# A change to a kernel

A Trainium2 kernel in Tile. Each change is traced through the code before it is run; then its result is given, and at the end why.

## The inputs

From the reference program:

~~~python
D_MODEL = 1024
BATCH = 1
SEQ = 512
DEPTH = 1
CHUNK = 64
EPS = 1e-6
LRU_WIDTH = D_MODEL
LRU_HEADS = 8
LRU_HEAD_DIM = LRU_WIDTH // LRU_HEADS
LRU_CONV = 4
LRU_C = 8.0
CONV_WIDTH = D_MODEL
CONV_GROUPS = 8
CONV_K = 3
N_BRANCHES = 2
IN_COLS = 2 * LRU_WIDTH + 3 * CONV_WIDTH + N_BRANCHES * D_MODEL
PEER_HEADS = 8
PEER_NKEYS = 128
PEER_N = PEER_NKEYS * PEER_NKEYS
PEER_DKEY = 256
PEER_HALF = PEER_DKEY // 2
PEER_TOPK = 16
PEER_BLOCK = 128
kernel_name = "hybrid_rglru_shortconv_peer"
_drawn_inputs = setup_inputs
def setup_inputs(seed: int = 0) -> dict:
    key = jax.random.key(seed)
    ks = jax.random.split(key, 20)
    f = jnp.float32
    L = DEPTH
    def nrm(k, shape, scale):
        return jax.random.normal(k, shape, f) * scale
    x = nrm(ks[0], (BATCH, SEQ, D_MODEL), 1.0)
    norm1_g = 1.0 + nrm(ks[1], (L, D_MODEL), 0.02)
    w_in = nrm(ks[2], (L, D_MODEL, IN_COLS), D_MODEL ** -0.5)
    conv_a_w = nrm(ks[3], (L, LRU_CONV, LRU_WIDTH), LRU_CONV ** -0.5)
    conv_a_b = nrm(ks[4], (L, LRU_WIDTH), 0.01)
    w_a = nrm(ks[5], (L, LRU_HEADS, LRU_HEAD_DIM, LRU_HEAD_DIM), LRU_HEAD_DIM ** -0.5)
    b_a = nrm(ks[6], (L, LRU_WIDTH), 0.01)
    w_x = nrm(ks[7], (L, LRU_HEADS, LRU_HEAD_DIM, LRU_HEAD_DIM), LRU_HEAD_DIM ** -0.5)
    b_x = nrm(ks[8], (L, LRU_WIDTH), 0.01)
    a_init = jax.random.uniform(ks[9], (L, LRU_WIDTH), f, 0.9, 0.999)
    sig = a_init ** (1.0 / LRU_C)
    lru_lambda = jnp.log(sig) - jnp.log1p(-sig)
    conv_b_w = nrm(ks[10], (L, CONV_K, CONV_WIDTH), CONV_K ** -0.5)
    w_out = nrm(ks[11], (L, D_MODEL, D_MODEL), D_MODEL ** -0.5)
    norm2_g = 1.0 + nrm(ks[12], (L, D_MODEL), 0.02)
    peer_wq = nrm(ks[13], (L, D_MODEL, PEER_HEADS * PEER_DKEY), D_MODEL ** -0.5)
    peer_subkeys = nrm(ks[14], (L, PEER_HEADS, 2, PEER_NKEYS, PEER_HALF), PEER_HALF ** -0.5)
    peer_u = nrm(ks[15], (L, PEER_N, D_MODEL), D_MODEL ** -0.5)
    peer_v = nrm(ks[16], (L, PEER_N, D_MODEL), PEER_HEADS ** -0.5)
    final_g = 1.0 + nrm(ks[17], (D_MODEL,), 0.02)
    return {"x": x, "norm1_g": norm1_g, "w_in": w_in, "conv_a_w": conv_a_w, "conv_a_b": conv_a_b,
            "w_a": w_a, "b_a": b_a, "w_x": w_x, "b_x": b_x, "lru_lambda": lru_lambda,
            "conv_b_w": conv_b_w, "w_out": w_out, "norm2_g": norm2_g, "peer_wq": peer_wq,
            "peer_subkeys": peer_subkeys, "peer_u": peer_u, "peer_v": peer_v, "final_g": final_g}
def setup_inputs(seed=0):
    import zlib
    import numpy as np
    out = dict(_drawn_inputs(seed))
    spreads = {}
    factors = {'b_a': 51.297, 'b_x': 38.198, 'final_g': 8.238}
    for name, (base, spread) in spreads.items():
        noise = np.random.default_rng([zlib.crc32(name.encode()), seed]).standard_normal(out[name].shape)
        drawn = base * np.exp(spread * noise) if base else spread * noise
        out[name] = __import__('jax').numpy.asarray(drawn.astype(out[name].dtype))
    for name, factor in factors.items():
        out[name] = (out[name] * factor).astype(out[name].dtype)
    return out
~~~

## The kernel

This version passes the check below.

~~~python
from contextlib import ExitStack, contextmanager
import concourse.bass as bass
import concourse.tile as tile
from concourse import mybir
from concourse.masks import make_identity
from concourse._compat import with_exitstack
F32 = mybir.dt.float32
F32R = mybir.dt.float32r
F16 = mybir.dt.float16
I32 = mybir.dt.int32
U32 = mybir.dt.uint32
AF = mybir.ActivationFunctionType
ALU = mybir.AluOpType
AX = mybir.AxisListType
P = 128
S = 512
D = 1024
KD = D // P
NTT = S // P
HEADS = 8
TOPK = 16
NKEY = 128
NDT = NTT - 1
TD = NDT * P
EPS = 1e-6
LRU_C = 8.0
GSC = 16384.0
NEG = -3.0e38
CROWS = [16 // (a + 1) for a in range(16)]
NC = sum(CROWS)
CGROUPS = [(0, 1, 16), (1, 1, 8), (2, 1, 5), (3, 1, 4), (4, 1, 3), (5, 3, 2), (8, 8, 1)]
OC = 8
AHEAD = 6
SPILL = 54
OB = 2
HST = (0, 0, 0, 0) + (1,) * 13 + (1, 1, 1, 1, 1, 1)
HB = (6, 6, 8)
HPRE = 2
HPRO = 2
HPRO2 = 1
GSTEP = (1, 0)
OPOOL = ()
SB = 3
RB = 7
GTAIL = 0.5
LATE = 2
GLEFT = 3
GR = 3
TWO = ("xa", "xc", "cv", "hh", "yb", "gga", "sma")
@with_exitstack
def tile_block(ctx: ExitStack, tc: tile.TileContext, x, w_in, vecs, w_ax, w_out, n2row, w_q, skT,
               uT, u_tab, v_tab, frow, out, dbg=None):
    nc = tc.nc
    sync, act, dve, pool, pe = nc.sync, nc.scalar, nc.vector, nc.gpsimd, nc.tensor
    const = ctx.enter_context(tc.tile_pool(name="const", bufs=1))
    strm = ctx.enter_context(tc.tile_pool(name="strm", bufs=1))
    ps = ctx.enter_context(tc.tile_pool(name="ps", bufs=1, space=bass.MemoryType.PSUM))
    dram = ctx.enter_context(tc.tile_pool(name="dram", bufs=1, space=bass.MemoryType.DRAM))
    def ps_a(name):
        return ps.tile([P, 512], F32, tag="a", name=name, bufs=2)
    def ps_b(name):
        return ps.tile([P, 512], F32, tag="b", name=name, bufs=6)
    ident = const.tile([P, P], F32, name="ident")
    make_identity(nc, ident)
    vec = const.tile([P, 13, KD], F32, name="vec")
    one = const.tile([P, 1], F32, name="one")
    dve.memset(one, 1.0)
    act.activation(one, one, AF.Sqrt)
    x2d = dram.tile([NTT, P, D], F32, name="x2d")
    def dump(name, ap):
        if dbg is not None and name in dbg:
            sync.dma_start(dbg[name], ap)
    def load(src, name, nsub=None):
        raw = strm.tile([P, D], F32, tag="raw", name=f"raw_{name}", bufs=RB)
        dst = raw if nsub is None else raw.rearrange("p (a b) -> p a b", a=nsub)
        sync.dma_start(dst, src)
        return raw
    def split(raw, name, lo_eng):
        hi = strm.tile([P, D], F32R, tag="hi", name=f"hi_{name}", bufs=SB)
        lo = strm.tile([P, D], F32R, tag="lo", name=f"lo_{name}", bufs=SB)
        act.activation(hi, raw, AF.Copy)
        lo_eng.tensor_tensor(lo, raw, hi, op=ALU.subtract)
        return hi, lo
    def load_split(src, name, lo_eng, nsub=None):
        return split(load(src, name, nsub), name, lo_eng)
    def sumsq(src, dst, pl, name):
        junk = pl.tile([P, D], F32, tag="junk", name=f"nj_{name}", bufs=1)
        act.activation(junk[:, :src.shape[1]], src, AF.Square, accum_out=dst)
    def rstd_of(ss, pl, name):
        n = ss.shape[1]
        ms, y, w = [pl.tile([P, n], F32, tag=f"nst{n}{m}", name=f"nst{m}_{name}", bufs=2) for m in range(3)]
        dve.tensor_scalar(ms, ss, 1.0 / D, EPS, op0=ALU.mult, op1=ALU.add)
        act.activation(y, ms, AF.Sqrt)
        dve.reciprocal(y, y)
        dve.tensor_tensor(w, y, y, op=ALU.mult)
        dve.tensor_tensor(w, w, ms, op=ALU.mult)
        dve.tensor_scalar(w, w, -0.5, 1.5, op0=ALU.mult, op1=ALU.add)
        dve.tensor_tensor(y, y, w, op=ALU.mult)
        return y
    def norm_scale(pl, rs, name):
        xns = []
        xa_ = pl.tile([P, NTT, D], F32, tag="mh", name=name, bufs=1)
        for t in range(NTT):
            xn = xa_[:, t, :]
            if t % 2 == 0:
                dve.tensor_scalar(xn, xs[t], rs[:, t:t + 1], None, op0=ALU.mult)
            else:
                act.activation(xn, xs[t], AF.Copy, scale=rs[:, t:t + 1])
            xns.append(xn)
        return xns
    def transpose_split(srcs, g_row, hi, lo, name):
        n = len(srcs) * P
        pts = [(ps_a if k < 2 else ps_b)(f"pt_{name}_{k}") for k in range(KD)]
        for t, s_ in enumerate(srcs):
            for k in range(KD):
                pe.transpose(pts[k][:, t * P:(t + 1) * P], s_[:, k * P:(k + 1) * P], ident)
        for k in range(KD):
            g = vec[:, g_row, k:k + 1]
            act.activation(hi[:, k, :], pts[k][:, :n], AF.Copy, scale=g)
            dve.scalar_tensor_tensor(lo[:, k, :], pts[k][:, :n], g, hi[:, k, :], op0=ALU.mult, op1=ALU.subtract)
    def mm3(pt, wh, wl, xh, xl, ks, start=True, stop=True):
        n = len(ks)
        for m, k in enumerate(ks):
            pe.matmul(pt, wh(k), xh(k), start=start and m == 0, stop=False)
            pe.matmul(pt, wh(k), xl(k), start=False, stop=False)
            pe.matmul(pt, wl(k), xh(k), start=False, stop=stop and m == n - 1)
    a1h = const.tile([P, KD, S], F32R, name="a1h")
    a1l = const.tile([P, KD, S], F32R, name="a1l")
    with ExitStack() as fctx:
        fp = fctx.enter_context(tc.tile_pool(name="fp", bufs=1))
        xs = []
        for t in range(NTT):
            xt = fp.tile([P, D], F32, name=f"x{t}")
            sync.dma_start(xt, x[t * P:(t + 1) * P, :])
            xs.append(xt)
        sync.dma_start(vec, vecs)
        ss1 = fp.tile([P, NTT], F32, name="ss1")
        for t in range(NTT):
            sumsq(xs[t], ss1[:, t:t + 1], fp, f"n1_{t}")
        transpose_split(norm_scale(fp, rstd_of(ss1, fp, "n1"), "xn"), 11, a1h, a1l, "n1")
        ml = fp.tile([P, KD, S], F32R, name="ml")
        sp = fp.tile([P, KD], F32, name="sp")
        lam = vec[:, 7, :]
        ab = fp.tile([P, KD], F32, name="sp_ab")
        y = fp.tile([P, KD], F32, name="sp_y")
        z = fp.tile([P, KD], F32, name="sp_z")
        z2 = fp.tile([P, KD], F32, name="sp_z2")
        q = fp.tile([P, KD], F32, name="sp_q")
        act.activation(ab, lam, AF.Abs)
        act.activation(y, ab, AF.Exp, scale=-1.0)
        dve.tensor_scalar(z, y, 2.0, None, op0=ALU.add)
        dve.reciprocal(z, z)
        dve.tensor_tensor(z, z, y, op=ALU.mult)
        dve.tensor_tensor(z2, z, z, op=ALU.mult)
        dve.tensor_scalar(q, z2, 1.0 / 19, 1.0 / 17, op0=ALU.mult, op1=ALU.add)
        for m in (15, 13, 11, 9, 7, 5, 3, 1):
            dve.tensor_tensor(q, q, z2, op=ALU.mult)
            dve.tensor_scalar(q, q, 1.0 / m, None, op0=ALU.add)
        dve.tensor_tensor(q, q, z, op=ALU.mult)
        dve.tensor_scalar(ab, lam, -1.0, 0.0, op0=ALU.mult, op1=ALU.max)
        dve.scalar_tensor_tensor(sp, q, 2.0, ab, op0=ALU.mult, op1=ALU.add)
        dve.tensor_scalar(sp, sp, LRU_C / 2.0, None, op0=ALU.mult)
        mh = fp.tile([P, KD, S], F32R, tag="mh", name="mh", bufs=1)
        def tmp(name, shape=None, dt=F32):
            tag = name.split("_")[0]
            return fp.tile(shape or [P, S], dt, tag=tag, name=name, bufs=2 if tag in TWO else 1)
        def section(s, c):
            hi, lo = load_split(w_in[s * KD + c], f"in{s}_{c}", dve)
            pt = ps_a(f"pin{s}_{c}") if s % 2 else ps_b(f"pin{s}_{c}")
            mm3(pt, lambda k: hi[:, k * P:(k + 1) * P], lambda k: lo[:, k * P:(k + 1) * P],
                lambda k: a1h[:, k, :], lambda k: a1l[:, k, :], range(KD))
            return pt
        def v(row, c):
            return vec[:, row, c:c + 1]
        for c in range(KD):
            pxa = section(0, c)
            xa = tmp(f"xa_{c}", [P, S + 3])
            dve.memset(xa[:, 0:3], 0.0)
            act.activation(xa[:, 3:], pxa, AF.Copy)
            xc = tmp(f"xc_{c}")
            dve.tensor_scalar(xc, xa[:, 0:S], v(0, c), v(4, c), op0=ALU.mult, op1=ALU.add)
            for j in range(1, 4):
                dve.scalar_tensor_tensor(xc, xa[:, j:j + S], v(j, c), xc, op0=ALU.mult, op1=ALU.add)
            xch = tmp(f"xch_{c}", dt=F32R)
            xcl = tmp(f"xcl_{c}", dt=F32R)
            act.activation(xch, xc, AF.Copy)
            dve.tensor_tensor(xcl, xc, xch, op=ALU.subtract)
            wax = tmp(f"wax_{c}", [P, 2, P])
            sync.dma_start(wax, w_ax[c])
            waxh = tmp(f"waxh_{c}", [P, 2, P], F32R)
            waxl = tmp(f"waxl_{c}", [P, 2, P], F32R)
            act.activation(waxh, wax, AF.Copy)
            dve.tensor_tensor(waxl, wax, waxh, op=ALU.subtract)
            pga = section(1, c)
            gga = tmp(f"gga_{c}")
            act.activation(gga, pga, AF.Gelu_apprx_tanh)
            pcb = section(4, c)
            cbs = tmp(f"cbs_{c}")
            act.activation(cbs, pcb, AF.Copy)
            pgt = []
            for g in range(2):
                pt = ps_b(f"pgt{g}_{c}")
                mm3(pt, lambda k: waxh[:, g, :], lambda k: waxl[:, g, :],
                    lambda k: xch, lambda k: xcl, [0])
                pgt.append(pt)
            rg = tmp(f"rg_{c}")
            ig = tmp(f"ig_{c}")
            act.activation(rg, pgt[0], AF.Sigmoid, bias=v(5, c))
            act.activation(ig, pgt[1], AF.Sigmoid, bias=v(6, c))
            th = tmp(f"th_{c}")
            act.activation(th, rg, AF.Tanh, scale=sp[:, c:c + 1])
            sq = tmp(f"sq_{c}")
            act.activation(sq, th, AF.Sqrt)
            rc = tmp(f"rc_{c}")
            dve.tensor_scalar(rc, th, 1.0, None, op0=ALU.add)
            dve.reciprocal(rc, rc)
            aa = tmp(f"aa_{c}")
            dve.tensor_scalar(aa, th, -1.0, 1.0, op0=ALU.mult, op1=ALU.add)
            dve.tensor_tensor(aa, aa, rc, op=ALU.mult)
            dve.scalar_tensor_tensor(sq, sq, 2.0, rc, op0=ALU.mult, op1=ALU.mult)
            dve.tensor_tensor(ig, ig, xc, op=ALU.mult)
            dve.tensor_tensor(sq, sq, ig, op=ALU.mult)
            hh = tmp(f"hh_{c}")
            dve.tensor_tensor_scan(hh, aa, sq, initial=0.0, op0=ALU.mult, op1=ALU.add)
            dve.tensor_tensor(hh, hh, gga, op=ALU.mult)
            pvb = section(2, c)
            cv = tmp(f"cv_{c}", [P, S + 2])
            dve.memset(cv[:, 0:2], 0.0)
            dve.tensor_tensor(cv[:, 2:], pvb, cbs, op=ALU.mult)
            yb = tmp(f"yb_{c}")
            dve.tensor_scalar(yb, cv[:, 0:S], v(8, c), None, op0=ALU.mult)
            for j in range(1, 3):
                dve.scalar_tensor_tensor(yb, cv[:, j:j + S], v(8 + j, c), yb, op0=ALU.mult, op1=ALU.add)
            pbb = section(3, c)
            dve.tensor_tensor(yb, pbb, yb, op=ALU.mult)
            pma = section(5, c)
            sma = tmp(f"sma_{c}")
            act.activation(sma, pma, AF.Sigmoid)
            pmb = section(6, c)
            smb = tmp(f"smb_{c}")
            act.activation(smb, pmb, AF.Sigmoid)
            dve.tensor_tensor(hh, hh, sma, op=ALU.mult)
            dve.tensor_tensor(yb, yb, smb, op=ALU.mult)
            dve.tensor_tensor(hh, hh, yb, op=ALU.add)
            act.activation(mh[:, c, :], hh, AF.Copy)
            dve.tensor_tensor(ml[:, c, :], hh, mh[:, c, :], op=ALU.subtract)
        ss2 = fp.tile([P, 2, NTT], F32, name="ss2")
        for h in range(2):
            pts = [ps_b(f"po{h}_{t}") for t in range(NTT)]
            for kp in range(4):
                src = w_out[kp * 256:(kp + 1) * 256, h * 512:(h + 1) * 512].rearrange("(a p) d -> p a d", p=P)
                hi, lo = load_split(src, f"out{h}_{kp}", dve, nsub=2)
                for t in range(NTT):
                    mm3(pts[t], lambda k: mh[:, k, t * P:(t + 1) * P], lambda k: ml[:, k, t * P:(t + 1) * P],
                        lambda k: hi[:, (k % 2) * 512:(k % 2 + 1) * 512], lambda k: lo[:, (k % 2) * 512:(k % 2 + 1) * 512],
                        [2 * kp, 2 * kp + 1], start=kp == 0, stop=kp == 3)
            for t in range(NTT):
                sl = slice(h * 512, (h + 1) * 512)
                dve.tensor_tensor(xs[t][:, sl], pts[t], xs[t][:, sl], op=ALU.add)
                sumsq(xs[t][:, sl], ss2[:, h, t:t + 1], fp, f"n2_{h}_{t}")
            if h == 0:
                act.activation(one, ss2[:, 0, 0:1], AF.Sqrt)
        t0 = const.tile([P, D], F32, name="t0")
        n2b = fp.tile([P, D], F32, tag="junk", name="n2b", bufs=1)
        sync.dma_start(n2b, n2row.partition_broadcast(P))
        dve.tensor_tensor(ss2[:, 0], ss2[:, 0], ss2[:, 1], op=ALU.add)
        xns = norm_scale(fp, rstd_of(ss2[:, 0], fp, "n2"), "x2n")
        transpose_split(xns, 12, a1h, a1l, "n2")
        dve.tensor_tensor(t0, xns[0], n2b, op=ALU.mult)
        for t in range(NTT):
            act.dma_start(x2d[t], xs[t])
            dump(f"x2_{t}", xs[t])
    gp = ctx.enter_context(tc.tile_pool(name="gp", bufs=1))
    eall = gp.tile([P, NTT, P], F32, name="eall")
    gall = gp.tile([P, NTT, P], F32, name="gall")
    ei0 = gp.tile([P, P], I32, name="ei0")
    w0 = gp.tile([P, P], F32, name="w0")
    d0 = gp.tile([P, P], F32, name="d0")
    ha = ctx.enter_context(tc.tile_pool(name="ha", bufs=1))
    gidx = {}
    rpool = [(gp, GR)]
    def gather(tab, n, name):
        ix = gidx.get(name, ei0[:, n:n + 1])
        rp, nb = rpool[-1]
        rows = rp.tile([P, D], F32, tag="rows", name=name, bufs=nb)
        ins = pool.indirect_dma_start(out=rows, out_offset=None, in_=tab,
                                in_offset=bass.IndirectOffsetOnAxis(ap=ix, axis=0))
        tc.keep_in_program_order(ins)
        return rows
    dq = []
    def gather_u(n):
        rows = gather(u_tab, n, f"ru{n}")
        dq.append(lambda: dve.scalar_tensor_tensor(rows, rows, 1.0, t0, op0=ALU.mult, op1=ALU.mult,
                                                   accum_out=d0[:, n:n + 1]))
    def drain(left):
        while len(dq) > left:
            dq.pop(0)()
    def gather_w(h):
        hs = slice(h * TOPK, (h + 1) * TOPK)
        act.activation(w0[:, hs], d0[:, hs], AF.Gelu_apprx_tanh)
        dve.tensor_tensor(w0[:, hs], w0[:, hs], gall[:, 0, hs], op=ALU.mult)
    def gather_v(n):
        rows = gather(v_tab, n, f"rv{n}")
        dq.append(lambda: dve.scalar_tensor_tensor(acc0, rows, w0[:, n:n + 1], acc0, op0=ALU.mult, op1=ALU.add))
    hg = {}
    hn = 0
    @contextmanager
    def pinned():
        bb = nc.cur_bb.bb
        n0 = len(bb.instructions)
        yield
        last = {}
        for ins in bb.instructions[n0:]:
            e = ins.engine
            if e in last and e != mybir.EngineType.SP:
                tc.add_manual_dep(ins, last[e].name, mybir.DependencyInfo(
                    mybir.DependencyClass.NoSync, mybir.DependencyReason.DATA), reason="order")
            last[e] = ins
    def h_tile(i, lo_eng):
        hi, lo = load_split(uT[i], f"u{i}", lo_eng)
        h_act(i, h_mm(i, hi, lo))
    def h_mm(i, hi, lo):
        pt = ps_a(f"ph{i}")
        mm3(pt[:, :TD], lambda k: hi[:, k * P:(k + 1) * P], lambda k: lo[:, k * P:(k + 1) * P],
            lambda k: a1h[:, k, P:], lambda k: a1l[:, k, P:], range(KD))
        return pt
    def h_act(i, pt):
        g = ha.tile([P, TD], F32, tag="hg", name=f"hg{i}", bufs=AHEAD)
        act.activation(g, pt[:, :TD], AF.Gelu_apprx_tanh)
        if i >= NKEY - SPILL:
            act.dma_start(hd[i - (NKEY - SPILL)], g)
        else:
            hg[i] = g
    def h_get(i):
        if i not in hg:
            hg[i] = ha.tile([P, TD], F32, tag="hg", name=f"hr{i}", bufs=AHEAD)
            sync.dma_start(hg[i], hd[i - (NKEY - SPILL)])
        return hg[i]
    hd = dram.tile([max(SPILL, 1), P, TD], F32, name="hd")
    hord = list(range(NKEY - SPILL, NKEY)) + list(range(NKEY - SPILL))
    nlag = SPILL + AHEAD
    gd = dram.tile([P, P, TD], F32, name="gd")
    pend = []
    def flush():
        while pend:
            h_act(*pend.pop(0))
    def h_load():
        nonlocal hn
        if hn < nlag:
            raws.append((hord[hn], load(uT[hord[hn]], f"u{hord[hn]}")))
            hn += 1
    def h_split():
        if raws:
            i, raw = raws.pop(0)
            nxt.append((i, split(raw, f"u{i}", pool)))
    def h_run():
        if nxt:
            i, (hi, lo) = nxt.pop(0)
            pend.append((i, h_mm(i, hi, lo)))
    raws, nxt = [], []
    def h_turn(n):
        for _ in range(n):
            if len(raws) < 2:
                h_load()
            h_run()
            h_split()
            flush()
    order = pinned()
    order.__enter__()
    with ExitStack() as qctx:
        qp = qctx.enter_context(tc.tile_pool(name="qp", bufs=1))
        ic = qp.tile([P, NC, TOPK], F16, name="ic")
        pool.iota(ic, pattern=[[1, NC], [0, TOPK]], base=0, channel_multiplier=0, allow_small_or_imprecise_dtypes=True)
        def top16(items, w, nm):
            mrs = []
            for vals, idx, src in items:
                dve.max(vals[:, 0:8], src)
            for vals, idx, src in items:
                dve.max_index(idx[:, 0:8], vals[:, 0:8], src)
            for n, (vals, idx, src) in enumerate(items):
                mr = qp.tile([P, P], F32, tag="mr", name=f"mr_{nm}_{n}", bufs=NTT)
                dve.match_replace(out=mr[:, :w], in_to_replace=vals[:, 0:8], in_values=src, imm_value=NEG)
                mrs.append(mr)
            for mr, (vals, idx, src) in zip(mrs, items):
                dve.max(vals[:, 8:16], mr[:, :w])
            for mr, (vals, idx, src) in zip(mrs, items):
                dve.max_index(idx[:, 8:16], vals[:, 8:16], mr[:, :w])
        def cand(dst, a, b, eng):
            c0 = 0
            for (r0, nr, w) in CGROUPS:
                o = dst[:, :, c0:c0 + nr * w].rearrange("p t (r w) -> p t r w", r=nr)
                i0 = a[:, :, r0:r0 + nr].unsqueeze(3).to_broadcast([P, NTT, nr, w])
                i1 = b[:, :, 0:w].unsqueeze(2).to_broadcast([P, NTT, nr, w])
                eng.tensor_tensor(o, i0, i1, op=ALU.add)
                c0 += nr * w
        skh = qp.tile([P, 2 * HEADS, NKEY], F32R, name="skh")
        skl = qp.tile([P, 2 * HEADS, NKEY], F32R, name="skl")
        NM = 2 * HEADS
        qraw, qsp, pqs, qhl, pcs = {}, {}, {}, {}, {}
        hv = {}
        def q_load(m):
            if m < NM:
                qraw[m] = load(w_q[m], f"q{m}")
        def q_split(m):
            if m < NM:
                hi = qp.tile([P, D], F32R, tag="qhi", name=f"qhi{m}", bufs=3)
                lo = qp.tile([P, D], F32R, tag="qlo", name=f"qlo{m}", bufs=3)
                act.activation(hi, qraw[m], AF.Copy)
                pool.tensor_tensor(lo, qraw[m], hi, op=ALU.subtract)
                qsp[m] = (hi, lo)
        def q_mm(m):
            hi, lo = qsp.pop(m)
            pqs[m] = ps_a(f"pq{m}")
            mm3(pqs[m], lambda k: hi[:, k * P:(k + 1) * P], lambda k: lo[:, k * P:(k + 1) * P],
                lambda k: a1h[:, k, :], lambda k: a1l[:, k, :], range(KD))
        def q_hl(m):
            qh = qp.tile([P, S], F32R, tag="qh", name=f"qh{m}", bufs=2)
            ql = qp.tile([P, S], F32R, tag="ql", name=f"ql{m}", bufs=2)
            act.activation(qh, pqs[m], AF.Copy)
            dve.tensor_tensor(ql, pqs[m], qh, op=ALU.subtract)
            qhl[m] = (qh, ql)
        def sc_mm(m):
            qh, ql = qhl.pop(m)
            psc = ps_b(f"psc{m}")
            mm3(psc, lambda k: skh[:, m, :], lambda k: skl[:, m, :], lambda k: qh, lambda k: ql, [0])
            scs = qp.tile([P, S], F32, tag="scs", name=f"scs{m}", bufs=2)
            act.activation(scs, psc, AF.Copy)
            pcs[m] = scs
        def sc_tr(m):
            scs = pcs[m]
            pcs[m] = ps_b(f"pc{m}")
            for t in range(NTT):
                pe.transpose(pcs[m][:, t * P:(t + 1) * P], scs[:, t * P:(t + 1) * P], ident)
        def sc_top(m):
            h, p2 = divmod(m, 2)
            if p2 == 0:
                hv[h] = dict(
                    st=qp.tile([P, 2, NTT, TOPK], F32, tag="st", name=f"st{h}", bufs=2),
                    si=qp.tile([P, 2, NTT, TOPK], U32, tag="si", name=f"si{h}", bufs=2))
            pc = pcs.pop(m)
            top16([(hv[h]["st"][:, p2, t, :], hv[h]["si"][:, p2, t, :], pc[:, t * P:(t + 1) * P])
                   for t in range(NTT)], P, f"s{m}")
        def head_cand(h):
            v_ = hv[h]
            st, si = v_["st"], v_["si"]
            sf = qp.tile([P, 2, NTT, TOPK], F32, tag="sf", name=f"sf{h}", bufs=2)
            dve.tensor_copy(sf, si)
            dve.tensor_scalar(sf[:, 0], sf[:, 0], float(NKEY), None, op0=ALU.mult)
            cv = qp.tile([P, NTT, NC], F32, tag="cv", name=f"cv{h}", bufs=2)
            ce = v_["ce"] = qp.tile([P, NTT, NC], F32, tag="ce", name=f"ce{h}", bufs=3)
            cand(cv, st[:, 0], st[:, 1], dve)
            cand(ce, sf[:, 0], sf[:, 1], pool)
            be = v_["be"] = qp.tile([P, NTT, TOPK], F32, tag="be", name=f"be{h}", bufs=3)
            po = qp.tile([P, NTT, TOPK], U32, tag="po", name=f"po{h}", bufs=2)
            pf = v_["pf"] = qp.tile([P, NTT, TOPK], F16, tag="pf", name=f"pf{h}", bufs=2)
            top16([(be[:, t, :], po[:, t, :], cv[:, t, :]) for t in range(NTT)], NC, f"c{h}")
            dve.tensor_copy(pf, po)
            ex = v_["ex"] = qp.tile([P, NTT, TOPK], F32, tag="ex", name=f"ex{h}", bufs=2)
            dve.tensor_tensor(ex, be, be[:, :, 0:1].to_broadcast([P, NTT, TOPK]), op=ALU.subtract)
        def head_eq(h):
            v_ = hv[h]
            v_["ev"] = []
            for t in range(NTT):
                eq = qp.tile([P, NC, TOPK], F16, tag="eq", name=f"eq{h}_{t}", bufs=3)
                ev = qp.tile([P, NC, TOPK], F32, tag="ev", name=f"ev{h}_{t}", bufs=7)
                dve.tensor_tensor(eq, ic, v_["pf"][:, t, :].unsqueeze(1).to_broadcast([P, NC, TOPK]), op=ALU.is_equal)
                v_["ev"].append((eq, ev))
            act.activation(v_["ex"], v_["ex"], AF.Exp)
        def head_mul(h, ts):
            for t in ts:
                eq, ev = hv[h]["ev"][t]
                pool.tensor_tensor(ev, eq, hv[h]["ce"][:, t, :].unsqueeze(2).to_broadcast([P, NC, TOPK]), op=ALU.mult)
        def head_sum(h):
            v_ = hv.pop(h)
            hs = slice(h * TOPK, (h + 1) * TOPK)
            ex = v_["ex"]
            sm = qp.tile([P, NTT], F32, tag="sm", name=f"sm{h}", bufs=2)
            dve.tensor_reduce(sm, ex, op=ALU.add, axis=AX.X)
            dve.reciprocal(sm, sm)
            dve.tensor_tensor(gall[:, :, hs], ex, sm.unsqueeze(2).to_broadcast([P, NTT, TOPK]), op=ALU.mult)
            for t in range(NTT):
                dve.tensor_reduce(eall[:, t, hs], v_["ev"][t][1].rearrange("p c k -> p k c"), op=ALU.add, axis=AX.X)
            dve.tensor_copy(ei0[:, hs], eall[:, 0, hs])
        q_load(0)
        q_load(1)
        q_split(0)
        for m in range(2):
            raw = load(skT[:, m * HEADS:(m + 1) * HEADS, :], f"sk{m}", nsub=HEADS)
            rv = raw.rearrange("p (a b) -> p a b", a=HEADS)
            msl = slice(m * HEADS, (m + 1) * HEADS)
            act.activation(skh[:, msl, :], rv, AF.Copy)
            dve.tensor_tensor(skl[:, msl, :], rv, skh[:, msl, :], op=ALU.subtract)
        q_load(2)
        q_split(1)
        for s_ in range(NM + 7):
            q_load(s_ + 3)
            q_split(s_ + 2)
            if s_ == 1:
                for _ in range(HPRE):
                    h_load()
                    h_split()
            if s_ < NM:
                q_mm(s_)
            if 0 <= s_ - 1 < NM:
                sc_mm(s_ - 1)
            if 0 <= s_ - 2 < NM:
                sc_top(s_ - 2)
            h, odd = divmod(s_ - 3, 2)
            if odd == 0:
                if 0 <= h < HEADS:
                    head_cand(h)
                if 0 <= h - 1 < HEADS:
                    head_mul(h - 1, (2, 3))
            else:
                if 0 <= h < HEADS:
                    head_eq(h)
                    head_mul(h, (0, 1))
                if 0 <= h - 1 < HEADS:
                    head_sum(h - 1)
            if s_ < NM:
                q_hl(s_)
            h_turn(HST[s_])
            if 0 <= s_ - 1 < NM:
                sc_tr(s_ - 1)
    dump("eall", eall)
    dump("gall", gall)
    gsched = []
    for h in range(HEADS):
        for n in range(h * TOPK, (h + 1) * TOPK):
            gsched.append((gather_u, n))
        if h > 0:
            gsched.append((gather_w, h - 1))
            for n in range((h - 1) * TOPK, h * TOPK):
                gsched.append((gather_v, n))
    gsched.append((gather_w, HEADS - 1))
    for n in range((HEADS - 1) * TOPK, HEADS * TOPK):
        gsched.append((gather_v, n))
    gpos = [0]
    def gather_release(n, i):
        names, p = [], gpos[0]
        while len(names) < n and p < len(gsched):
            f, a = gsched[p]
            if f is not gather_w:
                names.append(("ru" if f is gather_u else "rv") + str(a))
            p += 1
        if names:
            t = dp.tile([P, 4], I32, tag="eix", name=f"eix{i}", bufs=4)
            for m, nm in enumerate(names):
                c = int(nm[2:])
                tc.keep_in_program_order(act.activation(t[:, m:m + 1], eall[:, 0, c:c + 1], AF.Copy))
                gidx[nm] = t[:, m:m + 1]
    def gather_steps(n, left=0):
        while n > 0 and gpos[0] < len(gsched):
            f, a = gsched[gpos[0]]
            f(a)
            drain(left)
            gpos[0] += 1
            if f is not gather_w:
                n -= 1
    with ExitStack() as gctx:
        op = gctx.enter_context(tc.tile_pool(name="op", bufs=1))
        io = op.tile([P, P, OC], F16, name="io")
        pool.iota(io, pattern=[[1, P], [0, OC]], base=0, channel_multiplier=0, allow_small_or_imprecise_dtypes=True)
        if True:
            h_turn(HPRO)
            pte = ps_b("pte")
            ptg = ps_b("ptg")
            for t in range(NDT):
                pe.transpose(pte[:, t * P:(t + 1) * P], eall[:, 1 + t, :], ident)
                pe.transpose(ptg[:, t * P:(t + 1) * P], gall[:, 1 + t, :], ident)
            ei = op.tile([P, TD], I32, name="ei")
            e2 = op.tile([P, TD], I32, name="e2")
            i16 = op.tile([P, TD], F16, name="i16")
            j16 = op.tile([P, TD], F16, name="j16")
            gs = op.tile([P, TD], F32, name="gs")
            g1 = op.tile([P, TD], F16, name="g1")
            g2 = op.tile([P, TD], F16, name="g2")
            dve.tensor_copy(ei, pte[:, :TD])
            dve.tensor_scalar(e2, ei, 7, None, op0=ALU.arith_shift_right)
            dve.tensor_copy(i16, e2)
            dve.tensor_scalar(e2, ei, NKEY - 1, None, op0=ALU.bitwise_and)
            dve.tensor_copy(j16, e2)
            dve.tensor_scalar(gs, ptg[:, :TD], GSC, None, op0=ALU.mult)
            dve.tensor_copy(g1, gs)
            dve.tensor_tensor(g2, gs, g1, op=ALU.subtract)
            h_turn(HPRO2)
            for t_ in range(NDT):
                stg = op.tile([P, P, P], F32, tag="stg", name=f"stg{t_}", bufs=1)
                for s_ in range(P // OC):
                    sub = t_ * (P // OC) + s_
                    ts = slice(sub * OC, (sub + 1) * OC)
                    def bc(tl):
                        return tl[:, ts].unsqueeze(1).to_broadcast([P, P, OC])
                    oj, oi, o1, o2 = [op.tile([P, P, OC], F16, tag=n, name=f"{n}_{sub}", bufs=OB)
                                      for n in ("oj", "oi", "o1", "o2")]
                    dve.tensor_tensor(oi, io, bc(i16), op=ALU.is_equal)
                    dve.tensor_tensor(oj, io, bc(j16), op=ALU.is_equal)
                    (pool if sub % 4 in OPOOL else dve).tensor_tensor(o1, oi, bc(g1), op=ALU.mult)
                    dve.tensor_tensor(o2, oi, bc(g2), op=ALU.mult)
                    for q4 in range(OC // 4):
                        pg = ps_b(f"pg{sub}_{q4}")
                        for t in range(4):
                            o = pg[:, t * P:(t + 1) * P]
                            pe.matmul(o, oj[:, :, q4 * 4 + t], o1[:, :, q4 * 4 + t], start=True, stop=False)
                            pe.matmul(o, oj[:, :, q4 * 4 + t], o2[:, :, q4 * 4 + t], start=False, stop=True)
                        tt = s_ * OC + q4 * 4
                        act.activation(stg[:, :, tt:tt + 4], pg.rearrange("p (t i) -> p i t", t=4), AF.Copy)
                    if s_ % 2 == 0:
                        for _ in range(2 if s_ >= 8 else 1):
                            if len(raws) < RB:
                                h_load()
                        flush()
                        h_split()
                    if s_ % 2 == 1:
                        h_run()
                        gather_steps(GSTEP[(sub // 2) % len(GSTEP)], 2)
                for q4 in range(4):
                    sl = slice(q4 * 32, (q4 + 1) * 32)
                    sync.dma_start(gd[sl, :, t_ * P:(t_ + 1) * P].rearrange("i j t -> j i t"), stg[:, sl, :])
                for m in range(HB[t_]):
                    if len(raws) < RB:
                        h_load()
                    flush()
                    h_split()
                    h_run()
            while nxt or raws:
                flush()
                h_split()
                h_run()
            drain(0)
            flush()
    order.__exit__(None, None, None)
    dp = ctx.enter_context(tc.tile_pool(name="dp", bufs=1))
    rpool.append((dp, 6))
    acc0 = dp.tile([P, D], F32, name="acc0")
    dve.memset(acc0, 0.0)
    accs = [[ps_b(f"acc{t}_{h}") for h in range(2)] for t in range(NDT)]
    gdone = sum(1 for f, _ in gsched[:gpos[0]] if f is not gather_w)
    ng = 2 * P - gdone
    wts = [2 if i < NKEY - nlag else GTAIL if i < NKEY - 4 else 0 for i in range(NKEY)]
    pace, done = [], 0
    for i in range(NKEY):
        want = -(-ng * sum(wts[:i + 1]) // sum(wts))
        pace.append(int(want) - done)
        done = int(want)
    fgb = dp.tile([P, D], F32, name="fgb")
    x2s = [dp.tile([P, D], F32, name=f"x2s{t}") for t in range(NTT)]
    ssf = dp.tile([P, NTT, 2], F32, name="ssf")
    ssg = dp.tile([P, NTT], F32, name="ssg")
    def finish(t):
        x2 = x2s[t]
        for h in range(2):
            hsl = slice(h * 512, (h + 1) * 512)
            if t == 0:
                dve.tensor_tensor(x2[:, hsl], x2[:, hsl], acc0[:, hsl], op=ALU.add)
            else:
                dve.scalar_tensor_tensor(x2[:, hsl], accs[t - 1][h], 1.0 / GSC, x2[:, hsl],
                                         op0=ALU.mult, op1=ALU.add)
            sumsq(x2[:, hsl], ssf[:, t, h:h + 1], dp, f"nf_{t}_{h}")
        dve.tensor_tensor(ssg[:, t:t + 1], ssf[:, t, 0:1], ssf[:, t, 1:2], op=ALU.add)
        r = rstd_of(ssg[:, t:t + 1], dp, f"nf_{t}")
        for h in range(2):
            hsl = slice(h * 512, (h + 1) * 512)
            dve.scalar_tensor_tensor(x2[:, hsl], x2[:, hsl], r, fgb[:, hsl], op0=ALU.mult, op1=ALU.mult)
            sync.dma_start(out[t * P:(t + 1) * P, hsl], x2[:, hsl])
    def v_mm(i, t, hi, lo, wh, wl):
        ts = slice(t * P, (t + 1) * P)
        first, last = i == 0, i == NKEY - 1
        for h in range(2):
            hsl = slice(h * 512, (h + 1) * 512)
            pe.matmul(accs[t][h], wh[:, ts], hi[:, hsl], start=first, stop=False)
            pe.matmul(accs[t][h], wh[:, ts], lo[:, hsl], start=False, stop=False)
        for h in range(2):
            hsl = slice(h * 512, (h + 1) * 512)
            pe.matmul(accs[t][h], wl[:, ts], hi[:, hsl], start=False, stop=last)
    late = []
    for i in range(NKEY):
        hi, lo = load_split(v_tab[i * P:(i + 1) * P, :], f"v{i}", dve)
        gt = dp.tile([P, TD], F32, tag="gt", name=f"gt{i}", bufs=4)
        sync.dma_start(gt, gd[i])
        wf = dp.tile([P, TD], F32, tag="wf", name=f"wf{i}", bufs=2)
        wh = dp.tile([P, TD], F32R, tag="wh", name=f"wh{i}", bufs=3)
        wl = dp.tile([P, TD], F32R, tag="wl", name=f"wl{i}", bufs=3)
        dve.tensor_tensor(wf, gt, h_get(i), op=ALU.mult)
        act.activation(wh, wf, AF.Copy)
        dve.tensor_tensor(wl, wf, wh, op=ALU.subtract)
        if i < NKEY - LATE:
            for t in range(NDT):
                v_mm(i, t, hi, lo, wh, wl)
        else:
            late.append((hi, lo, wh, wl))
        if hn < NKEY:
            h_tile(hord[hn], dve)
            hn += 1
        gather_release(pace[i], i)
        gather_steps(pace[i], GLEFT)
        if i == 32:
            sync.dma_start(fgb, frow.partition_broadcast(P))
        if i in (36, 40, 44, 48):
            t = (i - 36) // 4
            sync.dma_start(x2s[t], x2d[t])
        if i == NKEY - LATE - 1:
            drain(0)
            finish(0)
    for t in range(NDT):
        for m, a in enumerate(late):
            v_mm(NKEY - LATE + m, t, *a)
        finish(t + 1)
def _layout(inp):
    import numpy as np
    a = {k: np.asarray(v) for k, v in inp.items()}
    c = np.ascontiguousarray
    vecs = np.concatenate([a["conv_a_w"][0], a["conv_a_b"], a["b_a"], a["b_x"], a["lru_lambda"],
                           a["conv_b_w"][0], a["norm1_g"], a["norm2_g"]], axis=0)
    return {
        "x": c(a["x"][0]),
        "w_in": c(a["w_in"][0].reshape(KD, P, 56, P).transpose(2, 1, 0, 3)).reshape(56, P, D),
        "vecs": c(vecs.reshape(13, KD, P).transpose(2, 0, 1)),
        "w_ax": c(np.stack([a["w_a"][0], a["w_x"][0]], axis=2)),
        "w_out": c(a["w_out"][0]),
        "n2row": c(a["norm2_g"]),
        "w_q": c(a["peer_wq"][0].reshape(KD, P, 16, P).transpose(2, 1, 0, 3)).reshape(16, P, D),
        "skT": c(a["peer_subkeys"][0].reshape(16, NKEY, P).transpose(2, 0, 1)),
        "uT": c(a["peer_u"][0].reshape(NKEY, P, KD, P).transpose(0, 3, 2, 1)).reshape(NKEY, P, D),
        "u_tab": c(a["peer_u"][0]),
        "v_tab": c(a["peer_v"][0]),
        "frow": c(a["final_g"].reshape(1, D)),
    }
_INS = ["x", "w_in", "vecs", "w_ax", "w_out", "n2row", "w_q", "skT", "uT", "u_tab", "v_tab", "frow"]
def kernel(**inputs):
    import concourse.bacc as _bacc
    import concourse.tile as _tile
    from concourse import mybir as _mybir
    from concourse.bass_utils import run_bass_kernel_spmd as _run
    nc = _bacc.Bacc("TRN2", target_bir_lowering=False, num_devices=1)
    lay = _layout(inputs)
    arrays, args = {}, []
    for name in _INS:
        arrays[f"in_{name}_dram"] = lay[name]
        args.append(nc.dram_tensor(f"in_{name}_dram", lay[name].shape, _mybir.dt.from_np(lay[name].dtype),
                                   kind="ExternalInput").ap())
    args.append(nc.dram_tensor("out_0_dram", (S, D), F32, kind="ExternalOutput").ap())
    with _tile.TileContext(nc) as tc:
        tile_block(tc, *args)
    r = _run(nc, [arrays], core_ids=[0])
    return r.results[0]["out_0_dram"].reshape(1, S, D)
~~~

## The check

Each version is built for the chip and then run in the instruction-level simulator with its race detector on. The run must end, and the outputs must be finite and agree with the reference within bounds. A version can fail by a data race, a semaphore race, a deadlock, NaN or inf, wrong values, a read of memory that it has not written, or a refusal by the build. The simulator fills memory that was never written with NaN and refuses most reads of bytes that still belong to an earlier tile. Tile gives a tile its slot at its first write; tiles of one tag take their slots in the order in which the code first writes them, while other ready work may be reordered; a deadlock over slots is found when the kernel is built.

## Change 1, to the kernel above

~~~diff
--- before.py
+++ after.py
@@ -466,10 +466,10 @@
                 dve.tensor_tensor(eq, ic, v_["pf"][:, t, :].unsqueeze(1).to_broadcast([P, NC, TOPK]), op=ALU.is_equal)
                 v_["ev"].append((eq, ev))
             act.activation(v_["ex"], v_["ex"], AF.Exp)
-        def head_mul(h, ts):
+        def head_mul(h, ts, eng=None):
             for t in ts:
                 eq, ev = hv[h]["ev"][t]
-                pool.tensor_tensor(ev, eq, hv[h]["ce"][:, t, :].unsqueeze(2).to_broadcast([P, NC, TOPK]), op=ALU.mult)
+                (eng or pool).tensor_tensor(ev, eq, hv[h]["ce"][:, t, :].unsqueeze(2).to_broadcast([P, NC, TOPK]), op=ALU.mult)
         def head_sum(h):
             v_ = hv.pop(h)
             hs = slice(h * TOPK, (h + 1) * TOPK)
@@ -478,7 +478,7 @@
             dve.tensor_reduce(sm, ex, op=ALU.add, axis=AX.X)
             dve.reciprocal(sm, sm)
             dve.tensor_tensor(gall[:, :, hs], ex, sm.unsqueeze(2).to_broadcast([P, NTT, TOPK]), op=ALU.mult)
-            for t in range(NTT):
+            for t in (1, 2, 3, 0):
                 dve.tensor_reduce(eall[:, t, hs], v_["ev"][t][1].rearrange("p c k -> p k c"), op=ALU.add, axis=AX.X)
             dve.tensor_copy(ei0[:, hs], eall[:, 0, hs])
         q_load(0)
@@ -492,7 +492,7 @@
             dve.tensor_tensor(skl[:, msl, :], rv, skh[:, msl, :], op=ALU.subtract)
         q_load(2)
         q_split(1)
-        for s_ in range(NM + 7):
+        for s_ in range(NM + 4):
             q_load(s_ + 3)
             q_split(s_ + 2)
             if s_ == 1:
@@ -509,13 +509,19 @@
             if odd == 0:
                 if 0 <= h < HEADS:
                     head_cand(h)
-                if 0 <= h - 1 < HEADS:
+                if 0 <= h - 1 < HEADS - 1:
                     head_mul(h - 1, (2, 3))
+                if h == HEADS:
+                    head_sum(h - 1)
             else:
-                if 0 <= h < HEADS:
+                if h == HEADS - 1:
+                    head_eq(h)
+                    head_mul(h, (1, 0))
+                    head_mul(h, (2, 3), dve)
+                elif 0 <= h < HEADS:
                     head_eq(h)
                     head_mul(h, (0, 1))
-                if 0 <= h - 1 < HEADS:
+                if 0 <= h - 1 < HEADS - 1:
                     head_sum(h - 1)
             if s_ < NM:
                 q_hl(s_)
~~~

### Trace

1. The hunks, in order.
   - `head_mul` gains `eng=None` and issues `(eng or pool).tensor_tensor(ev, eq, ...)`. It touches tags `eq` (3 slots), `ev` (7 slots) and `ce`.
   - `head_sum` reduces the token tiles in the order 1, 2, 3, 0 into `eall[:, t, hs]`.
   - The loop becomes `range(NM + 4)`, so s_ runs 0..19 rather than 0..22. It touches `HST`, `h_turn` and `hn`.
   - Even branch: `head_mul(h - 1, (2, 3))` only for heads 0..6, and `head_sum(7)` when h == 8.
   - Odd branch: at h == 7, `head_eq(7)`, then multiplies of tiles 1, 0 on GpSimd and 2, 3 on the vector engine. `head_sum(h - 1)` is limited to heads 0..6.

2. New operands of `head_mul`: is a vector `tensor_tensor` legal with F16 `eq`, a broadcast F32 `ce` and F32 `ev`? All three are SBUF tiles starting at partition 0. The instruction has two tensor inputs, and nothing is in PSUM. The vector engine computes in FP32, and `head_eq` already mixes dtypes and broadcasts in such an instruction. Legal.

3. `head_sum` order. `dve.tensor_copy(ei0[:, hs], eall[:, 0, hs])` follows all four reduces in the code, and the write of `eall[:, 0, hs]` precedes it, so Tile tracks that read after write. The four destinations are disjoint. Closed by the copy still standing last.

4. Coverage of the shortened loop, with `h, odd = divmod(s_ - 3, 2)`.
   - s_ = 3: h=0, odd 0, `head_cand(0)`.
   - s_ = 4: `head_eq(0)`, multiplies 0, 1.
   - s_ = 5: `head_cand(1)` and `head_mul(0, (2, 3))`.
   - s_ = 6: `head_eq(1)`, multiplies, then `head_sum(0)`.
   - s_ = 16: h=6, `head_eq(6)`, `head_mul(6, (0, 1))`, `head_sum(5)`.
   - s_ = 17: `head_cand(7)`, `head_mul(6, (2, 3))`.
   - s_ = 18: `head_eq(7)`, `head_mul(7, (1, 0))`, `head_mul(7, (2, 3), dve)`, then `head_sum(6)`.
   - s_ = 19: h=8, `head_sum(7)`.
   Every head is multiplied in four tiles and summed once. `sc_mm` ends at s_ = 16 and `sc_top` at s_ = 17, so no score step is cut off.

5. Does losing three `h_turn(1)` calls starve the later stage? `HPRE` gives hn = 2; s_ = 4..19 give 16 more, so 18; `HPRO` and `HPRO2` bring 21. In t_ = 0 the sub-loop loads 4 + 8 = 12 and `HB` 6, so 39, with 4 entries in `raws`. In t_ = 1 the sub-loop loads 4 + 2 + 2 + 1 + 1 = 10 because of `len(raws) < RB`, then 6 more: 55. In t_ = 2 four loads give 59 and s_ = 8 gives 60 = `nlag`. The `while nxt or raws` loop empties the rest. So `h_get(0)` still finds `hg[0]`, and the H tiles are complete.

6. `eq` slots at s_ = 18. `head_eq(7)` writes four `eq` tiles with `bufs=3`. Can the fourth get a slot? Head 6's `eq` tiles were consumed by its multiplies at s_ = 16 and 17. The fourth write waits for a multiply of head 7 on GpSimd. The first of those, tile 1, reads `eq7_1`, already written, and takes an `ev` slot. It is on another engine, so the vector engine waits only for GpSimd. Changing the order to (1, 0) does no harm here, provided `ev` slots are free.

7. `ev` slots at s_ = 18, with `bufs=7`. A tile takes its slot at its first write, which is in `head_mul`, and gives it back after its last reader, the `tensor_reduce` in `head_sum`.
   - Head 5's four tiles are read by `head_sum(5)` at s_ = 16 and returned.
   - Head 6's four tiles are written at s_ = 16 and 17; their readers are in `head_sum(6)`, at s_ = 18. Four slots held.
   - Head 7: tile 1 on GpSimd, fifth; tile 0 on GpSimd, sixth; tile 2 on the vector engine, seventh.
   - Head 7 tile 3 on the vector engine needs an eighth.
   Before the change only head 7's tiles 0 and 1 were first written before `head_sum(6)` in the code, for a peak of 4 + 2 = 6 in that order; tiles 2 and 3 came at s_ = 19, after it. The constant 7 suited that.

8. Can a `tensor_reduce` of `head_sum(6)` run ahead of the multiply of tile 3? Both are on the vector engine: `dve` passed as `eng`, and `dve.tensor_reduce(eall[:, t, hs], ...)`. The whole stretch lies inside `order = pinned()`, entered before the `qp` pool and left after the gather stage. On exit it goes over every instruction and calls `tc.add_manual_dep(ins, last[e].name, ...)`, for every engine but SP. So each vector instruction depends on the vector instruction before it in the code. In `else:` the line `head_mul(h, (2, 3), dve)` stands before `head_sum(h - 1)`. The reduces of head 6 are ordered after the multiply of tile 3.

9. The cycle: multiply `ev7_3` needs an `ev` slot. Head 6's four slots need the reduces of `head_sum(6)`, which follow that multiply in the pinned order. The slots of head 7's own tiles 0, 1 and 2 need `head_sum(7)` at s_ = 19, later still on the same engine. No other engine reads `ev`. Could GpSimd take the slots in another order to help? Eight tiles must be first written before the first release in any order, against seven slots, so no order helps.

10. Remaining places: other head tags such as `ce` 3, `pf` 2, `ex` 2 and `be` 3 keep their allocation order in `head_cand`, and head 7's are the last of their tags. `head_sum(7)` pops `hv[7]` after all its multiplies, so no lookup is missing. SBUF sizes are unchanged.

11. Weighing: operands, coverage and H-tile counts hold. The single fault is the eighth live `ev` tile in a seven-slot tag, whose release sits behind it on the pinned vector queue. It arises on every schedule and is met when the slots are assigned at build time, so the forecast is a slot deadlock.

Verdict before the run: it deadlocks (chance of passing: 3 in 100).

### Result

The version deadlocked.

~~~text
DeadlockException: Deadlock detected!
Tile ev7_3_5059 (needed by I-5065, InstTensorTensor from kernel.py::472) is waiting for a slot of tag 'ev' of pool 'qp' (bufs=7); all of that tag's slots are held by ev6_0_4878, ev6_1_4881, ev6_2_4884, ev6_3_4887, ev7_0_5050, ev7_1_5053, ev7_2_5056.
Tile raw_u99_5677 (needed by I-5678, InstDMACopy from kernel.py::76) is waiting for a slot of tag 'raw' of pool 'strm' (bufs=7); all of that tag's slots are held by raw_u92_5158, raw_u93_5192, raw_u94_5249, raw_u95_5312, raw_u96_5403, raw_u97_5493, raw_u98_5587.
If the tiles on a line above must be live at the same time, raise bufs= for their tag or give some of them another tag.
  line 749, in kernel: with _tile.TileContext(nc) as tc:
~~~

## Trying a fix

Steps 7 to 9 found this. The message's ev7_3 is the eighth tile: ev6_0 to ev6_3 and ev7_0 to ev7_2 hold all 7 slots. A repair must put head_sum(6) before the vector multiplies; unlike an eighth slot, this takes no extra SBUF.

~~~diff
--- before.py
+++ after.py
@@ -518,9 +518,10 @@
                     head_eq(h)
                     head_mul(h, (1, 0))
+                    head_sum(h - 1)
                     head_mul(h, (2, 3), dve)
                 elif 0 <= h < HEADS:
                     head_eq(h)
                     head_mul(h, (0, 1))
-                if 0 <= h - 1 < HEADS - 1:
+                if 0 <= h - 1 < HEADS - 2:
                     head_sum(h - 1)
             if s_ < NM:
~~~

Two GpSimd multiplies of head 7 raise the live ev tiles to 6; head_sum(6) then frees four before tiles 2 and 3 are written, so the peak stays 6. The narrowed bound keeps head 6 from being summed twice, and heads 0 to 5 are unchanged. The waiting raw_u99 is likely only a consequence of the stalled queues. Later H loads still reach 60. The remaining risk is a fault hidden behind the first, which looks small. Chance of passing: 93 in 100.

The patched version passed the check.

The patched version passed, so summing head 6 after two GpSimd multiplies closes the cycle for the check; it was not run on a chip. It cures the fault and gives up only the start of the two vector multiplies ahead of that sum. "A repair must put head_sum(6) before the vector multiplies" is too strong: only tile 3's multiply lacks a slot. `bufs=8` on `ev` was not run.

## Why change 1 failed

Tile's slot rule decides the case: a tile holds a slot from its first write until its last access, for `ev` here its last reader, and tiles of one tag are first written in code order. `pinned()` adds the vector engine's order through `tc.add_manual_dep`. The passing kernel was protected because `head_mul(7, (2, 3))` ran on GpSimd, at s_ = 19, so on the pinned vector queue no multiply that needs an `ev` slot stood ahead of `head_sum(6)`.

On a chip. The build stops while the instructions are being ordered, so no program exists and nothing reaches a chip.

The trace in hindsight. The forecast was right, by the true cause; steps 7 to 9 decided it, and the pass of the patched version bears them out. Step 8's aside "left after the gather stage" is loose: `order.__exit__` stands before the main NKEY loop, where `gather_steps(pace[i], GLEFT)` still runs. The pinned region nevertheless covers `head_mul` and `head_sum`, so the finding stands.

Step 2 has a false support: in `head_eq` the tiles `ic`, `pf` and `eq` are all F16, so that instruction mixes no dtypes. A vector `tensor_tensor` of the passing kernel that does is `dve.tensor_tensor(g2, gs, g1, op=ALU.subtract)`, with F32 `gs` and F16 `g1`.

Step 9's "in any order" leaves out the rule it needs, that tiles of one tag are first written in code order. By the engine orders alone, GpSimd could have written `ev7_0` after the head 6 reduces, and seven slots would have sufficed.

The failed build left the vector multiplies, the reduce order and the shortened loop of steps 2 to 5 not run. The patched version keeps all three and passed with them together, though none was tested alone. The recount of step 5 holds: 18, 21, 39, 55, 60.

To carry over. When work that first writes tiles of a rotating tag is moved earlier, or their last reads later, recount the live tiles against `bufs` up to the first release. Then check whether a pinned engine order or a dependency places that release behind the write waiting for the slot.
